# A change to a kernel

A Trainium2 kernel in Tile for eight cores. Each change is traced through the code before it is run; then its result is given, and at the end why.

## The inputs

From the reference program:

~~~python
D_MODEL = 1024
BATCH = 1
SEQ = 512
DEPTH = 2
GRID_W = 64
CTX_LEN = 256
EPS = 1e-6
N_HEADS = 8
N_KV_HEADS = 2
GQA_GROUP = N_HEADS // N_KV_HEADS
HEAD_DIM = 64
AXIS_DIM = HEAD_DIM // 2
ATT_W = N_HEADS * HEAD_DIM
KV_W = N_KV_HEADS * HEAD_DIM
ATT_SCALE = HEAD_DIM ** -0.5
ROPE_THETA = 10000.0
Q_BLOCK = 128
SC_W = 512
CONV_K = 3
HY_W = 512
HY_ORDER = 2
HY_BANDS = 16
HY_EMB = 1 + 2 * HY_BANDS
HY_FH = 64
HY_FAST_DECAY = 0.3
HY_SLOW_DECAY = 1.5
HY_DECAY_TARGET = 1e-2
PEER_HEADS = 8
PEER_NKEYS = 128
PEER_N = PEER_NKEYS * PEER_NKEYS
PEER_DK = 128
PEER_TOPK = 16
PEER_CHUNK = 128
Q0 = 0
K0 = Q0 + ATT_W
V0 = K0 + KV_W
SC0 = V0 + KV_W
HY0 = SC0 + 3 * SC_W
GT0 = HY0 + (HY_ORDER + 1) * HY_W
IN_W = GT0 + 3 * D_MODEL
kernel_name = 'hybrid_attn_conv_hyena_peer_dit'
~~~

The reference program's inputs, by name, type and shape, before any split over the cores:

~~~text
x: bfloat16 [1, 512, 1024]
c: bfloat16 [1, 1024]
ctx: bfloat16 [1, 256, 1024]
c_ctx: bfloat16 [1024]
w_mod: bfloat16 [2, 1024, 6144]
b_mod: bfloat16 [2, 6144]
g_norm1: bfloat16 [2, 1024]
g_norm2: bfloat16 [2, 1024]
w_in: bfloat16 [2, 1024, 6912]
q_gain: bfloat16 [2, 64]
k_gain: bfloat16 [2, 64]
sc_conv_w: bfloat16 [2, 3, 512]
hy_conv_w: bfloat16 [2, 3, 1536]
hy_conv_b: bfloat16 [2, 1536]
hy_w1: bfloat16 [2, 33, 64]
hy_b1: bfloat16 [2, 64]
hy_f1: bfloat16 [2, 64]
hy_w2: bfloat16 [2, 64, 64]
hy_b2: bfloat16 [2, 64]
hy_f2: bfloat16 [2, 64]
hy_w3: bfloat16 [2, 64, 2048]
hy_decay: bfloat16 [2, 2, 512]
hy_bias: bfloat16 [2, 2, 512]
w_br_att: bfloat16 [2, 512, 1024]
w_br_sc: bfloat16 [2, 512, 1024]
w_br_hy: bfloat16 [2, 512, 1024]
w_out: bfloat16 [2, 1024, 1024]
peer_wq: bfloat16 [2, 1024, 1024]
peer_subkeys: bfloat16 [2, 8, 2, 128, 64]
peer_u: bfloat16 [2, 16384, 1024]
peer_v: bfloat16 [2, 16384, 1024]
g_final: bfloat16 [1024]
~~~

## The kernel

This version passes the check below. Parts that the changes do not touch are left out, as marked.

~~~python
import math
import numpy as np
import concourse.bass as bass
from concourse import mybir
F32 = mybir.dt.float32
F16 = mybir.dt.float16
BF16 = mybir.dt.bfloat16
I32 = mybir.dt.int32
AF = mybir.ActivationFunctionType
OP = mybir.AluOpType
AX = mybir.AxisListType
RG = [list(range(8))]
EPS = 1e-6
ALL = ("core_a", "core_b", "hbm")
Q0, K0, V0, SC0, HY0, GT0 = 0, 512, 640, 768, 2304, 3840
def input_shard_spec():
    return {
        "w_mod": (None, None, ALL),
        "b_mod": (None, ALL),
        "peer_u": (None, ALL, None),
        "peer_v": (None, ALL, None),
        "hy_decay": (None, None, ALL),
        "hy_bias": (None, None, ALL),
        "sc_conv_w": (None, None, ALL),
    }
def _dft(L):
    t = np.arange(L)[:, None].astype(np.float64)
    f = (np.arange(L)[None, :] + 0.5) * (2 * np.pi / (2 * L))
    c, s = np.cos(t * f), -np.sin(t * f)
    tc_n = L // 128
    fw = np.stack([c, s], 1).reshape(tc_n, 128, 2, L).transpose(1, 0, 2, 3)
    iv = np.stack([c.T, s.T], 1).reshape(tc_n, 128, 2, L).transpose(1, 0, 2, 3)
    return np.ascontiguousarray(fw).astype(np.float16), np.ascontiguousarray(iv).astype(np.float16)
def _ztab(L):
    t = np.linspace(0.0, 1.0, L, dtype=np.float32)[:, None]
    w = (2.0 * math.pi * np.arange(L, dtype=np.float32)[:, None] / L).astype(np.float32)
    b = np.linspace(1e-4, 15, 16, dtype=np.float32)[None, :]
    z = np.concatenate([t, np.cos(b * w), -np.sin(b * w)], -1)
    return np.ascontiguousarray(z.T).astype(np.float32)
# ... lines 40 to 53 left out
def kernel(tc, ins, outs):
# ... lines 55 to 57 left out
    V, S, G, T = nc.vector, nc.scalar, nc.gpsimd, nc.tensor
    def exch(dst, src, **kw):
        with tc.collective(replica_groups=RG, shared_outs=[dst], sems=1) as cc:
            (sem,) = cc.sems
            inc = cc.remote_dma_broadcast_einops(dst, src, remote_sem=sem, **kw)
            cc.wait_inc(sem, inc, acquire=[dst])
    class Coll:
        def __init__(self, outs, n=None):
            self.cm = tc.collective(replica_groups=RG, shared_outs=outs, sems=n or len(outs))
            self.cc = self.cm.__enter__()
            self.sems = list(self.cc.sems)
        def send(self, dst, src, **kw):
            sem = self.sems.pop(0)
            inc = self.cc.remote_dma_broadcast_einops(dst, src, remote_sem=sem, **kw)
            self.cc.wait_inc(sem, inc, acquire=[dst])
        def close(self):
            assert not self.sems
            self.cm.__exit__(None, None, None)
    from contextlib import ExitStack
    es = ExitStack()
    perm = es.enter_context(tc.tile_pool(name="perm", bufs=1))
    psum = es.enter_context(tc.tile_pool(name="psum", bufs=1, space=bass.MemoryType.PSUM))
    def ps(shape, dt=F32, bufs=8):
        return psum.tile(shape, dt, tag="ps", bufs=bufs, name="ps", padded_shape=None)
    def rsqrt_ip(pool, x, shape, tag):
        y = pool.tile(shape, F32, name=tag + "y", tag=tag + "y")
        t = pool.tile(shape, F32, name=tag + "t", tag=tag + "t")
        y, t = y[:], t[:]
        V.tensor_scalar(out=y.bitcast(I32), in0=x.bitcast(I32), scalar1=-0.5, scalar2=float(0x5F3759DF),
                        op0=OP.mult, op1=OP.add)
        for it in range(2):
            V.tensor_tensor(out=t, in0=y, in1=y, op=OP.mult)
            V.scalar_tensor_tensor(out=t, in0=t, scalar=-0.5, in1=x, op0=OP.mult, op1=OP.mult)
            V.scalar_tensor_tensor(out=y if it < 1 else x, in0=t, scalar=1.5, in1=y, op0=OP.add, op1=OP.mult)
    epsT = perm.tile([128, 2], F32, name="epsT")
    V.memset(epsT[:], EPS)
    def warm_sqrt(after):
        S.activation(epsT[0:1, 1:2], after, AF.Sqrt)
    def rsqrt_mean(dst, src, count):
        S.activation(dst, src, AF.Sqrt, scale=1.0 / count, bias=epsT[0:dst.shape[0], 0:1])
        V.reciprocal(dst, dst)
    rowh = perm.tile([4, 128], BF16, name="rowh")
    for i, nm in enumerate(("hy_b1", "hy_f1", "hy_b2", "hy_f2")):
        G.dma_start(rowh[i:i + 1, :].rearrange("o (l n) -> o l n", l=2), ins[nm].rearrange("(o l) n -> o l n", o=1))
    ident = perm.tile([128, 128], F32, name="ident")
# ... lines 103 to 105 left out
    identb = perm.tile([128, 128], BF16, name="identb")
    V.tensor_copy(identb[:], ident[:])
    identh = perm.tile([128, 128], F16, name="identh")
    V.tensor_copy(identh[:], ident[:])
    onesh = perm.tile([128, 128], F16, name="onesh")
    V.memset(onesh[:], 1.0)
    onesb = perm.tile([128, 128], BF16, name="onesb")
    V.memset(onesb[:], 1.0)
    rows = perm.tile([52, 128], BF16, name="rows")
# ... lines 115 to 118 left out
    iota128 = perm.tile([96, 128], I32, name="iota128")
    iotaX = perm.tile([128, 128, 8], F16, name="iotaX")
    vecs = perm.tile([128, 60], F32, name="vecs")
    w_in_t, wst = {}, {}
    def load_w_in(l, gate=None):
        t = perm.tile([128, 8, 1024], BF16, tag="w_in", name="w_in")
# ... lines 125 to 137 left out
    def load_wqkv(l, dst):
        for i in range(2):
            nc.sync.dma_start(dst[:, 4 * i:4 * i + 4, :],
                              ins["w_in"][l, 512 * i:512 * i + 512, 0:768].rearrange("(k p) n -> p k n", p=128))
        return dst
    def load_wbr(l):
        t = perm.tile([128, 3, 4, 1024], BF16, tag="wbr", name="wbr")
        for i, br in enumerate(("w_br_att", "w_br_sc", "w_br_hy")):
            nc.sync.dma_start(t[:, i], ins[br][l].rearrange("(p q) d -> p q d", q=4))
        return t
    def load_rows(name, l, tag, dst=None):
        if dst is None:
            dst = perm.tile([128, 8, 1024], BF16, tag=tag, name=tag + "r")
        for i in range(2):
            nc.sync.dma_start(dst[:, 4 * i:4 * i + 4, :],
                              ins[name][l, 512 * i:512 * i + 512, :].rearrange("(k p) d -> p k d", p=128))
        return dst
    modT = [perm.tile([128, 48, 2], F32, name=f"modT{l}") for l in range(2)]
    boot = perm.tile([128, 16384], BF16, tag="uT", name="boot")
    wm0 = boot[:, 0:6144].rearrange("p (k n) -> p k n", k=8)
    att_p = {0: tc.tile_pool(name="att0", bufs=1), 1: tc.tile_pool(name="att1", bufs=1)}
    att0 = att_p[0].__enter__()
    own0 = tc.tile_pool(name="own0", bufs=1)
    own0p = own0.__enter__()
    filt0 = tc.tile_pool(name="filt0", bufs=1)
    fp0 = filt0.__enter__()
    zt = fp0.tile([33, 768], F32, name="zt")
    w3b = fp0.tile([128, 512], BF16, name="w3b")
    V.memset(w3b[:], 0.0)
    crow = perm.tile([16, 128], BF16, name="crow")
# ... lines 168 to 172 left out
    xo = perm.tile([128, 1024], BF16, name="xo", tag="ust")
# ... lines 174 to 178 left out
    cT = perm.tile([128, 8, 4], F16, name="cT")
    th = fp0.tile([16, 128], F32, name="th")
    S.activation(th[:], crow[:], AF.Tanh, scale=0.5)
    S.dma_start(zt[:], nc.inline_tensor(np.concatenate([_ztab(512), _ztab(256)], 1), name="zt")[:, :])
    w1b = fp0.tile([33, 2, 64], BF16, name="w1b")
    S.dma_start(w1b[:], ins["hy_w1"].rearrange("l k n -> k l n"))
    w2b = fp0.tile([128, 128], BF16, name="w2b")
# ... lines 186 to 189 left out
    tneg = fp0.tile([128, 6], F32, name="tneg")
    S.dma_start(tneg[:], nc.inline_tensor(np.ascontiguousarray(-tt), name="tneg")[:, :])
    decb = fp0.tile([128, 2, 2, 64], BF16, name="decb")
    S.dma_start(decb[:], ins["hy_decay"][:, :, :].partition_broadcast(128))
    hbias = perm.tile([128, 2, 2, 64], BF16, name="hbias")
    S.dma_start(hbias[:], ins["hy_bias"][:, :, :].partition_broadcast(128))
    sil = fp0.tile([16, 128], F32, name="sil")
    V.tensor_scalar(out=sil[:], in0=th[:], scalar1=1.0, scalar2=0.5, op0=OP.add, op1=OP.mult)
    V.tensor_tensor(out=sil[:], in0=sil[:], in1=crow[:], op=OP.mult)
# ... lines 199 to 202 left out
    V.tensor_tensor(out=cT[:, :, 2:4], in0=cpv, in1=cT[:, :, 0:2], op=OP.subtract)
    def modulation(l, wm):
        mown = perm.tile([128, 6, 2], F32, name=f"mown{l}")
        mall = perm.tile([128, 8, 12], F32, name=f"mall{l}")
# ... lines 207 to 211 left out
        V.tensor_tensor(out=mown[:], in0=mps[:, :, 0:2],
                        in1=vecs[:, 40 + 6 * l:46 + 6 * l].unsqueeze(2).to_broadcast([128, 6, 2]), op=OP.add)
        V.tensor_tensor(out=mown[:], in0=mown[:], in1=mps[:, :, 2:4], op=OP.add)
        exch(mall[:], mown[:].rearrange("p j c -> p (j c)"), repeat="R p f -> S p R f")
        return mall
    def modulation_end(l, mall):
        m = modT[l]
        V.tensor_copy(m[:].rearrange("p (r j) c -> p r (j c)", r=8), mall[:])
        for base, row in ((8, 8 * l), (32, 16 + 8 * l)):
            sl = m[:, base:base + 8, :]
            V.tensor_scalar(out=sl, in0=sl, scalar1=1.0, scalar2=None, op0=OP.add)
            V.tensor_tensor(out=sl, in0=sl, in1=vecs[:, row:row + 8].unsqueeze(2).to_broadcast([128, 8, 2]),
                            op=OP.mult)
# ... lines 225 to 229 left out
    def expand(pool, l, base, n, name, t=None):
        if t is None:
            t = pool.tile([128, 8, 96], F32, name=name, tag=name)
        V.tensor_copy(t[:, :, 0:64], modT[l][:, base:base + 8, 0:1].to_broadcast([128, 8, 64]))
        if n == 96:
            V.tensor_copy(t[:, :, 64:96], modT[l][:, base:base + 8, 1:2].to_broadcast([128, 8, 32]))
        return t
    w1f = fp0.tile([33, 128], F32, name="w1f")
    V.tensor_copy(w1f[:], w1b[:].rearrange("p l n -> p (l n)"))
    w2f = fp0.tile([128, 128], F32, name="w2f")
    V.tensor_copy(w2f[:], w2b[:])
    ff = fp0.tile([128, 4], F32, name="ff")
    for i in range(2):
        V.tensor_scalar(out=ff[:, 2 * i:2 * i + 1], in0=vecs[:, 53 + 2 * i:54 + 2 * i], scalar1=1.0 / (2 * math.pi),
                        scalar2=None, op0=OP.mult)
        V.tensor_tensor(out=ff[:, 2 * i + 1:2 * i + 2], in0=vecs[:, 52 + 2 * i:53 + 2 * i],
                        in1=ff[:, 2 * i:2 * i + 1], op=OP.mult)
    adec = fp0.tile([128, 2, 2, 64], F32, name="adec")
# ... lines 248 to 250 left out
    def const_after(pool, value, src, name):
        c = pool.tile([128, 1], F32, name=name)
        n = src.shape[0]
        if n < 128:
            V.memset(c[:], value)
        V.tensor_scalar(out=c[0:n], in0=src, scalar1=0.0, scalar2=value, op0=OP.mult, op1=OP.add)
        return c[:]
    def filter_taps():
        win = fp0.tile([128, 6, 4, 64], F32, name="win")
# ... lines 260 to 263 left out
        M = 12582912.0
        cur, w = zt, w1f
        for st in range(2):
            u = fp0.tile([128, 768], F32, name="u", tag="u")
# ... lines 268 to 273 left out
            kq = fp0.tile([128, 768], F32, name="kq", tag="kq")
            V.tensor_scalar(out=kq[:], in0=u[:], scalar1=order["mcol"] if st else M, scalar2=None, op0=OP.add)
            V.scalar_tensor_tensor(out=u[:], in0=kq[:], scalar=M, in1=u[:], op0=OP.subtract, op1=OP.subtract)
            hs = fp0.tile([128, 768], F16 if st else F32, name="hs", tag=f"hs{st}")
# ... lines 278 to 322 left out
    def filter_dft(l, L, fw):
        nt = L // 128
        K = perm.tile([128, nt, 3, 2, 64], F32, name=f"K{l}_{L}")
        filt[(l, L)] = K
        rn = rns[(l, L)].unsqueeze(1).to_broadcast([128, 2, 128])
        bias = hbias[:, l].rearrange("p o c -> p (o c)").unsqueeze(1).to_broadcast([128, 2, 128])
        for f2 in range(nt // 2):
            pk = ps([128, 2, 2, 128])
            for fi in range(2):
                f = f2 * 2 + fi
                for ri in range(2):
                    for t in range(nt):
                        T.matmul(pk[:, fi, ri], lhsT=fw[:, t, ri, f * 128:(f + 1) * 128], rhs=abs_[(l, L)][:, ri, t],
                                 start=(t == 0), stop=(t == nt - 1))
            Kf = K[:, 2 * f2:2 * f2 + 2].rearrange("p f i o c -> p f i (o c)")
            for i in range(2):
# ... lines 339 to 343 left out
    xT = perm.tile([128, 8, 96], F32, name="xT")
    def rstd_of(pool, src, n, mid=None, fast=True):
        sq = pool.tile([128, 8, 96], BF16, name="sq", tag="sq")
# ... lines 347 to 354 left out
        r = pool.tile([128, 96], F32, name="rs", tag="rs")
# ... lines 356 to 358 left out
        V.tensor_scalar(out=r[:, 0:n], in0=pr[:, 0:n], scalar1=1.0 / 1024, scalar2=EPS, op0=OP.mult, op1=OP.add)
        rsqrt_ip(pool, r[:, 0:n], [128, n], "rq")
        return r
    def load_cw(l):
        cwr = perm.tile([8, 128], BF16, name="cwr", tag="cwr")
        V.memset(cwr[:], 0.0)
        hw, hb, sw = ins["hy_conv_w"], ins["hy_conv_b"], ins["sc_conv_w"]
        nc.sync.dma_start(cwr[0:3, 0:64], hw[l, :, bass.ds(pid * 64, 64)])
        nc.sync.dma_start(cwr[0:3, 64:128], hw[l, :, bass.ds(512 + pid * 64, 64)])
        nc.sync.dma_start(cwr[3:4, 0:64], hb[l:l + 1, bass.ds(pid * 64, 64)])
        nc.sync.dma_start(cwr[3:4, 64:128], hb[l:l + 1, bass.ds(512 + pid * 64, 64)])
        nc.sync.dma_start(cwr[4:7, 0:64], sw[l])
        nc.sync.dma_start(cwr[4:7, 64:128], hw[l, :, bass.ds(1024 + pid * 64, 64)])
        nc.sync.dma_start(cwr[7:8, 64:128], hb[l:l + 1, bass.ds(1024 + pid * 64, 64)])
        return cwr
    def own_qkv(l, pool, coll, dsts, hi, lo, mid=None, between=None):
        gain = pool.tile([96, 2, 64], BF16, name="gain")
        G.dma_start(gain[:, 0, :], ins["q_gain"][l].partition_broadcast(96))
        G.dma_start(gain[:, 1, :], ins["k_gain"][l].partition_broadcast(96))
        rope = (pool.tile([96, 128], F32, name="rope")[:] if l else boot[0:96, 12032:12288].bitcast(F32)).rearrange(
# ... lines 379 to 382 left out
        def tile_at(o, p, sh, dt, name):
            if l:
                return pool.tile([p] + sh, dt, name=name, tag="sqo" if name == "xw" else name)
            m = int(np.prod(sh)) * (2 if dt == F32 else 1)
            v = boot[0:p, o:o + m].bitcast(dt)
            return v.rearrange("p (a b) -> p a b", a=sh[0]) if len(sh) == 2 else v
        cg = pool.tile([96, 2, 64], F32, name="cg")
        V.tensor_tensor(out=cg[:], in0=gain[:], in1=rope[:, 0:1].to_broadcast([96, 2, 64]), op=OP.mult)
        sg = pool.tile([96, 2, 2, 2, 16], F32, name="sg")
        gsw = gain[:].rearrange("p q (h k c) -> p q h k c", h=2, k=2)
# ... lines 393 to 413 left out
        rs = pool.tile([96, 10], F32, name="rso")
        V.reduce_sum(out=rs[:], in_=sq[:].rearrange("p (h c) -> p h c", c=64), axis=AX.X)
        rsqrt_mean(rs[:], rs[:], 64)
        xn = (pool.tile([96, 640], F32, name="xn")[:] if l else boot[0:96, 10752:12032].bitcast(F32)).rearrange(
            "p (h c) -> p h c", c=64)
        V.tensor_tensor(out=xn[:, 0:8], in0=pq[:].rearrange("p (h c) -> p h c", c=64),
                        in1=rs[:, 0:8].unsqueeze(2).to_broadcast([96, 8, 64]), op=OP.mult)
        V.tensor_tensor(out=xn[:, 8:10], in0=pk[:, 0:128].rearrange("p (h c) -> p h c", c=64),
                        in1=rs[:, 8:10].unsqueeze(2).to_broadcast([96, 2, 64]), op=OP.mult)
# ... lines 423 to 426 left out
        xr = (pool.tile([96, 640], F32, name="xr", tag="GT")[:] if l else boot[0:96, 9216:10496].bitcast(F32)).rearrange(
# ... lines 428 to 431 left out
        for q, (a, b) in enumerate(((0, 8), (8, 10))):
            m = b - a
            V.tensor_tensor(out=xr[:, a:b], in0=xn[:, a:b], in1=cg[:, q:q + 1].to_broadcast([96, m, 64]), op=OP.mult)
            for k in range(2):
                V.tensor_tensor(out=xwv[:, a:b, :, k], in0=xnv[:, a:b, :, 1 - k],
                                in1=sg[:, q, :, k].unsqueeze(1).to_broadcast([96, m, 2, 16]), op=OP.mult)
        V.tensor_tensor(out=xr, in0=xr, in1=xw[:], op=OP.add)
        if mid is not None:
            mid()
        split = lo is not None
        kd, kw = (128, 192) if split else (64, 96)
        sL = tile_at(1792, kd, [8, 64], F16, "sL")
        sC = tile_at(2304, kd, [8, 32], F16, "sC") if split else None
        sK = tile_at(2560, kd, [8, kw], F16, "sK")
        if split:
            G.memset(sK[64:128, :, 96:192], 0.0)
        ptk = ps([64, 2, 96])
        for g in range(2):
            T.transpose(ptk[:, g], xr[:, 8 + g], ident[0:96, 0:96])
        ptq = [ps([64, 4, 96]) for _ in range(2)]
        for g in range(2):
            for i in range(4):
                T.transpose(ptq[g][:, i], xr[:, 4 * g + i], ident[0:96, 0:96])
        skv = sK[:].rearrange("p (g i) t -> p g i t", g=2)
        bc = ptk[:].unsqueeze(2).to_broadcast([64, 2, 4, 96])
        if split:
            khl = pool.tile([64, 2, 2, 96], F16, name="khl")
            S.activation(khl[:, 0], ptk[:], AF.Copy)
            V.tensor_tensor(out=khl[:, 1], in0=ptk[:], in1=khl[:, 0], op=OP.subtract)
            kb = [khl[:, i].unsqueeze(2).to_broadcast([64, 2, 4, 96]) for i in range(2)]
            S.activation(skv[0:64, :, :, 0:96], kb[0], AF.Copy)
            V.tensor_copy(skv[0:64, :, :, 96:192], kb[1])
            V.tensor_copy(skv[64:128, :, :, 0:96], kb[0])
        else:
            S.activation(skv[:], bc, AF.Copy)
        qTL, qTC, kk, vv = dsts
        a2a = {"rearrange": "R p S f -> S p R f"}
        coll.send(kk, sK[:], **a2a)
        for g in range(2):
            pt = ptq[g]
            for dst, a, b in ((sL, 0, 64), (sC, 64, 96)):
                if dst is None:
                    continue
                S.activation(dst[0:64, 4 * g:4 * g + 4], pt[:, :, a:b], AF.Copy)
                if split:
                    V.tensor_tensor(out=dst[64:128, 4 * g:4 * g + 4], in0=pt[:, :, a:b],
                                    in1=dst[0:64, 4 * g:4 * g + 4], op=OP.subtract)
        coll.send(qTL, sL[:], **a2a)
        coll.send(vv, vs[:], rearrange="R (q a) S f -> S (R a) q f", sizes={"a": 16})
        if split:
            coll.send(qTC, sC[:], **a2a)
            order["done"] = sC[:, 7, 31:32]
    def open_start(l, apo):
        hall = perm.tile([128, 8, 8, 96], F16, tag="hall", name="hall")
        if l == 0:
            qTL = apo.tile([128, 8, 64], F16, name="qTL", tag="qTL")[:]
            qTC = apo.tile([128, 8, 32], F16, name="qTC", tag="qTC")[:]
            kk = apo.tile([128, 8, 192], F16, name="kk", tag="kk")[:]
            vv = apo.tile([128, 6, 64], F16, name="vv", tag="vv")[:]
            return hall, (qTL, qTC, kk, vv), Coll([hall[:], qTL, qTC, kk, vv])
        d = perm.tile([128, 3072], F16, tag="K0_512", name="dst1")
        qTL = d[0:64, 0:512].rearrange("p (r t) -> p r t", r=8)
        kk = d[0:64, 512:1280].rearrange("p (r t) -> p r t", r=8)
        vv = d[:, 1280:1664].rearrange("p (q t) -> p q t", q=6)
        return hall, (qTL, None, kk, vv), Coll([hall[:], d[:]], 4)
    def mix(l, apo, ap, hall, qkv, dft, cwr, fillers):
        nown = 96 if l == 0 else 64
        wi = w_in_t[l]
        seqs = [("L", 512, 0, 64, 1)] + ([("C", 256, 64, 96, 0)] if l == 0 else [])
        ysend = apo.tile([64, 8, 2, nown], F16, name="ysend", tag="ysend")
        ysenh = apo.tile([64, 8, nown], F16, name="ysenh", tag="ysenh")
        acc = apo.tile([128, 8, nown], F32, name="macc", tag="macc")
        gsend = apo.tile([128, 8, 3, nown], F16, name="gsend", tag="gsend")
        qTL, qTC, kk, vv = qkv
        split = l == 0
        ko = kk.rearrange("p R (h q a) -> p h q R a", h=2 if split else 1, a=16)
        def attn():
            yield from attend([0, 1, 2, 3], [(0, 4), (4, 6)], [0, 1, 2, 3, 4, 5], ysend[:, :, 0, 0:64])
            if l == 0:
                yield from attend([4, 5], [(4, 6)], [4, 5], ysend[:, :, 0, 64:96])
            mstate["coll"].send(yr[:].rearrange("p q b t -> p q (b t)"), ysend[:].rearrange("p s b t -> p s (b t)"),
                                rearrange="R (a q) S f -> S (R a) q f", sizes={"a": 16})
            for _ in range(3):
                yield
            wbr = wbr_t[l]
            for br in range(2):
                for h in range(2):
                    pm = ps([128, 4, nown])
                    for d4 in range(4):
                        for b in range(4):
                            dc = h * 4 + d4
                            T.matmul(pm[:, d4], lhsT=wbr[:, br, b, dc * 128:(dc + 1) * 128], rhs=yr[:, b, br, :],
                                     start=(b == 0), stop=(b == 3))
                    sl = slice(h * 4, h * 4 + 4)
                    gg = gr[:, sl, br, :]
                    if br == 0:
                        V.scalar_tensor_tensor(out=acc[:, sl], in0=gg, scalar=1.0, in1=pm[:], op0=OP.add, op1=OP.mult)
                    else:
                        tmp = ap.tile([128, 4, nown], F32, name="mtm", tag="mtm")
                        V.scalar_tensor_tensor(out=tmp[:], in0=gg, scalar=1.0, in1=pm[:], op0=OP.add, op1=OP.mult)
                        V.tensor_tensor(out=acc[:, sl], in0=acc[:, sl], in1=tmp[:], op=OP.add)
                    yield
        def attend(qtiles, kranges, ktiles, outs_):
            nk = sum(b - a for a, b in kranges) * 128
            nq = len(qtiles) * 128
            pT = ap.tile([128, 6, 512], F16, name="pT", tag="pT", bufs=1)
            def scores(qt):
                q = (qTL.rearrange("p R t -> p (R t)")[:, qt * 128:qt * 128 + 128] if qt < 4 else
                     qTC.rearrange("p R t -> p (R t)")[:, (qt - 4) * 128:(qt - 3) * 128])
                pss = []
                mx = ap.tile([128, 4], F32, name="mx", tag="mx", bufs=3)
                for i, (k0, k1) in enumerate(kranges):
                    kn = (k1 - k0) * 128
                    pp = ps([128, 512])
                    T.matmul(pp[:, 0:kn], lhsT=q, rhs=ko[:, 0, k0:k1], start=True, stop=not split)
                    if split:
                        T.matmul(pp[:, 0:kn], lhsT=q, rhs=ko[:, 1, k0:k1], start=False, stop=True)
                    V.reduce_max(out=mx[:, i:i + 1], in_=pp[:, 0:kn], axis=AX.X)
                    pss.append(pp)
                return pss, mx
            nxt = scores(qtiles[0])
            yield
            for qi, qt in enumerate(qtiles):
                pss, mx = nxt
                if len(kranges) == 2:
                    V.tensor_tensor(out=mx[:, 0:1], in0=mx[:, 0:1], in1=mx[:, 1:2], op=OP.max)
                V.tensor_scalar(out=mx[:, 2:3], in0=mx[:, 0:1], scalar1=-0.125, scalar2=None, op0=OP.mult)
                sm = ap.tile([128, 4], F32, name="sm", tag="sm", bufs=3)
                P = ap.tile([128, 768], F16, name="P", tag="P", bufs=2)
                o = 0
                for i, (k0, k1) in enumerate(kranges):
                    kn = (k1 - k0) * 128
                    S.activation(P[:, o:o + kn], pss[i][:, 0:kn], AF.Exp, bias=mx[:, 2:3], scale=0.125,
                                 accum_out=sm[:, i:i + 1])
                    o += kn
                if qi + 1 < len(qtiles):
                    nxt = scores(qtiles[qi + 1])
                    yield
                if len(kranges) == 2:
                    V.tensor_tensor(out=sm[:, 0:1], in0=sm[:, 0:1], in1=sm[:, 1:2], op=OP.add)
                V.reciprocal(sm[:, 2:3], sm[:, 0:1])
                V.tensor_scalar(out=P[:, 0:nk], in0=P[:, 0:nk], scalar1=sm[:, 2:3], scalar2=None, op0=OP.mult)
                pt = ps([128, 6, 128], F16)
                n = len(ktiles)
                for i in range(n):
                    T.transpose(pt[:, i], P[:, i * 128:(i + 1) * 128], identh[:])
                V.tensor_copy(pT[:, 0:n, qi * 128:(qi + 1) * 128], pt[:, 0:n])
                yield
            po = ps([64, 512])
            for i, kt in enumerate(ktiles):
                T.matmul(po[:, 0:nq], lhsT=vv[:, kt], rhs=pT[:, i, 0:nq], start=(i == 0), stop=(i == len(ktiles) - 1))
            S.activation(outs_, po[:, 0:nq].rearrange("p (s t) -> p s t", s=8), AF.Copy)
        pcw = ps([128, 8], BF16)
        T.transpose(pcw[:], cwr[:], identb[0:8, 0:8])
        cw = ap.tile([128, 8], F32, name="cw", tag="cw")
        V.tensor_copy(cw[:], pcw[:])
        def conv3(dst, src, w):
            S.activation(dst, src, AF.Identity, scale=cw[:, w + 1:w + 2], bias=cw[:, w + 3:w + 4])
            n = dst.shape[1]
            V.scalar_tensor_tensor(out=dst[:, 1:n], in0=src[:, 0:n - 1], scalar=cw[:, w:w + 1], in1=dst[:, 1:n],
                                   op0=OP.mult, op1=OP.add)
            V.scalar_tensor_tensor(out=dst[:, 0:n - 1], in0=src[:, 1:n], scalar=cw[:, w + 2:w + 3],
                                   in1=dst[:, 0:n - 1], op0=OP.mult, op1=OP.add)
        c2s, sc_done = {}, set()
        def tools(nm, N, t0, t1):
            def tl(shape, dt, name, bufs=1):
                return ap.tile(shape, dt, name=name + nm, tag=name + nm, bufs=bufs)
            def proj(c0):
                pp = ps([128, 512])
                for dc in range(8):
                    T.matmul(pp[:, 0:N], lhsT=wi[:, dc, c0:c0 + 128], rhs=hall[:, :, dc, t0:t1],
                             start=(dc == 0), stop=(dc == 7))
                return pp
            return tl, proj
        def shortc(nm, N, t0, t1):
            tl, proj = tools(nm, N, t0, t1)
            yield
            while not mod_sent:
                yield
            p3 = proj(256)
            cg = tl([64, N], F32, "cg")
            S.activation(cg[:], p3[0:64, 0:N], AF.Copy)
            bg = tl([64, N], F32, "bg")
            S.activation(bg[:], p3[64:128, 0:N], AF.Copy)
            p2 = proj(128)
            s2 = tl([128, N], F32, "s2")
            V.tensor_tensor(out=s2[0:64, :], in0=p2[0:64, 0:N], in1=cg[:], op=OP.mult)
            S.activation(s2[64:128, :], p2[64:128, 0:N], AF.Copy)
            c2 = c2s[nm]
            conv3(c2[:], s2[:], 4)
            yield
            V.tensor_tensor(out=ysend[:, :, 1, t0:t1], in0=c2[0:64, :].rearrange("p (s t) -> p s t", s=8),
                            in1=bg[:].rearrange("p (s t) -> p s t", s=8), op=OP.mult)
            while not started:
                yield
            sc_done.add(nm)
            gates_left.pop()
            if not gates_left:
                hall2 = perm.tile([128, 8, 8, nown], F16, tag="hall", name="hall2")
                coll = Coll([gr[:], yr[:], yrh[:], hall2[:]])
                mstate.update(coll=coll, hall=hall2)
                coll.send(gr[:].rearrange("p r b t -> p r (b t)"), gsend[:].rearrange("p s b t -> p s (b t)"),
                          rearrange="R p S f -> S p R f")
        def convs(nm, N, t0, t1):
            nt = N // 128
            fw, iv = dft[N]
            tl, proj = tools(nm, N, t0, t1)
            c2 = c2s[nm] = tl([128, N], F32, "c2")
            pgs = []
            for b in range(3):
                pgs.append(proj(384 + 128 * b))
                if b:
                    yield
            for b in range(3):
                S.activation(gsend[:, :, b, t0:t1], pgs[b][:, 0:N].rearrange("p (s t) -> p s t", s=8), AF.Tanh,
                             scale=0.5)
            yield
            p1 = proj(0)
            c1 = tl([128, N], F32, "c1")
            conv3(c1[:], p1[:, 0:N], 0)
            yield
            while N not in filt_done[l]:
                yield
            K = filt[(l, N)]
            ptv = ps([128, nt, 128])
            for t in range(nt):
                T.transpose(ptv[:, t], c1[:, t * 128:(t + 1) * 128], ident[:])
            nz = 2 if l == 0 else 1
            zin = tl([128, nt, 2, 64], F16, "zin", 2)
            S.activation(zin[:, :, 0], ptv[:, :, 0:64], AF.Copy)
            if nz == 2:
                V.tensor_tensor(out=zin[:, :, 1], in0=ptv[:, :, 0:64], in1=zin[:, :, 0], op=OP.subtract)
            x1 = tl([128, nt, 64], F32, "x1")
            S.activation(x1[:], ptv[:, :, 64:128], AF.Copy)
            yield
            for o in range(2):
                U = ps([128, nt, 2, 64])
                for f in range(nt):
                    for ri in range(2):
                        for t in range(nt):
                            for z in range(nz):
                                T.matmul(U[:, f, ri], lhsT=fw[:, t, ri, f * 128:(f + 1) * 128],
                                         rhs=zin[:, t, z], start=(t == 0 and z == 0),
                                         stop=(t == nt - 1 and z == nz - 1))
                    if f % 2:
                        yield
                Y = tl([128, nt, 2, 128], F16, "Y")
                V.memset(Y[:, :, :, 0:64], 0.0)
                m1 = tl([128, nt, 2, 64], F32, "s2")
                m2 = tl([128, nt, 2, 64], F32, "cg")
                for ri in range(2):
                    V.tensor_tensor(out=m1[:, :, ri], in0=U[:, :, ri], in1=K[:, :, 0, o], op=OP.mult)
                    V.tensor_tensor(out=m2[:, :, ri], in0=U[:, :, 1 - ri], in1=K[:, :, 2 - ri, o], op=OP.mult)
                V.tensor_tensor(out=Y[:, :, :, 64:128], in0=m1[:], in1=m2[:], op=OP.add)
                yield
                if o == 0:
                    py = ps([128, nt, 64])
                    for t in range(nt):
                        for f in range(nt):
                            for ri in range(2):
                                T.matmul(py[:, t], lhsT=iv[:, f, ri, t * 128:(t + 1) * 128], rhs=Y[:, f, ri, 64:128],
                                         start=(f == 0 and ri == 0), stop=(f == nt - 1 and ri == 1))
                    z1 = tl([128, nt, 64], F32, "z1")
                    V.scalar_tensor_tensor(out=z1[:], in0=py[:], scalar=1.0 / N, in1=x1[:],
                                           op0=OP.mult, op1=OP.mult)
                    zin = tl([128, nt, 2, 64], F16, "zin", 2)
                    S.activation(zin[:, :, 0], z1[:], AF.Copy)
                    if nz == 2:
                        V.tensor_tensor(out=zin[:, :, 1], in0=z1[:], in1=zin[:, :, 0], op=OP.subtract)
                    yield
                else:
                    while nm not in sc_done:
                        yield
                    py = ps([128, 512])
                    for f in range(nt):
                        for ri in range(2):
                            T.matmul(py[:, 0:N], lhsT=Y[:, f, ri, :], rhs=iv[:, f, ri, :],
                                     start=(f == 0 and ri == 0), stop=(f == nt - 1 and ri == 1))
                    V.scalar_tensor_tensor(out=ysenh[:, :, t0:t1],
                                           in0=py[64:128, 0:N].rearrange("p (s t) -> p s t", s=8), scalar=1.0 / N,
                                           in1=c2[64:128, :].rearrange("p (s t) -> p s t", s=8),
                                           op0=OP.mult, op1=OP.mult)
        gr = apo.tile([128, 8, 3, nown], F16, name="gr", tag="gr")
        yr = apo.tile([128, 4, 2, nown], F16, name="yr", tag="yr")
        yrh = apo.tile([128, 4, nown], F16, name="yrh", tag="yrh")
        mstate = {}
        gates_left = list(seqs)
        started = []
        cv = [convs(nm, N, t0, t1) for nm, N, t0, t1, _ in seqs]
        sc = [shortc(nm, N, t0, t1) for nm, N, t0, t1, _ in seqs]
        class run:
            @staticmethod
            def early():
                take(cv[0], 1)
            @staticmethod
            def rest(pre=None):
                started.append(1)
                sub = perm.tile([128, 1024], BF16, tag="ust", name="sub")
                nc.sync.dma_start(sub[:].rearrange("p (h q d) -> p h q d", h=8, q=2),
                                  ins["peer_subkeys"][l].rearrange("h p n d -> n h p d"))
                mstate.update(sub=sub)
                def filters():
                    for g in ([pre] if pre is not None else []) + fillers[:-1]:
                        yield from g
                def late_u():
                    while l == 0 and not filt_done[0]:
                        yield
                    gate = qTC if l == 0 else kk
                    ufill = load_u(l, dft["tile"], gate[0:1, 0, 0:1])
                    mstate.update(ufill=ufill)
                    for _ in range(6 if l else 3):
                        yield
                    for _ in range(NU[l]):
                        next(ufill)
                        yield
                for g in cv[1:]:
                    take(g, 3)
                take(cv[0], 3)
                at = attn()
                fg = filters()
                interleave([at, fg, cv[0], at] + cv[1:] + [fg] + sc + fillers[-1:] + [late_u()])
        return run, (ysenh, gr, yrh, acc, mstate)
    def merge(l, ap, ysenh, gr, yrh, acc, mstate):
        n = 96 if l == 0 else 64
        mstate["coll"].send(yrh[:], ysenh[:], rearrange="R (a q) S f -> S (R a) q f", sizes={"a": 16})
        wo = load_rows("w_out", l, "w_in")
        gt1 = expand(ap, l, GT1, n, "gt1x")
        subv = mstate["sub"][:].rearrange("p (h q d) -> p h q d", h=8, q=2)
        ufill = mstate["ufill"]
        take(ufill, 4)
        wbr = wbr_t[l]
        mm = ap.tile([128, 8, n], F16, name="mm", tag="mm")
        for h in range(2):
            pm = ps([128, 4, n])
            for d4 in range(4):
                for b in range(4):
                    dc = h * 4 + d4
                    T.matmul(pm[:, d4], lhsT=wbr[:, 2, b, dc * 128:(dc + 1) * 128], rhs=yrh[:, b, :],
                             start=(b == 0), stop=(b == 3))
            sl = slice(h * 4, h * 4 + 4)
            tmp = ap.tile([128, 4, n], F32, name="mtmp", tag="mtmp", bufs=2)
            V.scalar_tensor_tensor(out=tmp[:], in0=gr[:, sl, 2, :], scalar=1.0, in1=pm[:], op0=OP.add, op1=OP.mult)
            V.tensor_tensor(out=mm[:, sl], in0=acc[:, sl], in1=tmp[:], op=OP.add)
        wq_t[l] = perm.tile([128, 12288], BF16, tag="wbr", name="wqt")
        load_rows("peer_wq", l, None, wq_t[l][:, 0:8192].rearrange("p (k n) -> p k n", k=8))
        sbd = wq_t[l][:, 8192:10240].rearrange("p (h n) -> p h n", h=8)
        V.memset(sbd, 0.0)
        pst = ps([128, 8, 128], BF16)
        for h in range(8):
            T.transpose(pst[:, h], subv[:, h].rearrange("p a d -> p (a d)"), identb[:])
        V.tensor_copy(sbd[0:64, :, 0:128], pst[0:64])
        V.tensor_copy(sbd[64:128, :, 128:256], pst[64:128])
        pos = [ps([128, 4, n]) for _ in range(2)]
        for h in range(2):
            for d4 in range(4):
                for k in range(8):
                    dc = h * 4 + d4
                    T.matmul(pos[h][:, d4], lhsT=wo[:, k, dc * 128:(dc + 1) * 128], rhs=mm[:, k, :],
                             start=(k == 0), stop=(k == 7))
        for h in range(2):
            sl = slice(h * 4, h * 4 + 4)
            tmp = ap.tile([128, 4, n], F32, name="mtmp", tag="mtmp", bufs=2)
            V.scalar_tensor_tensor(out=tmp[:], in0=pos[h][:], scalar=0.5, in1=gt1[:, sl, 0:n],
                                   op0=OP.mult, op1=OP.mult)
            V.tensor_tensor(out=xT[:, sl, 0:n], in0=xT[:, sl, 0:n], in1=tmp[:], op=OP.add)
        take(ufill, 3)
        return ufill
    def norm_mod(pool, l, sc, sh, n, name, hilo=False, nt_=None):
        if nt_ is None:
            nt_ = pool.tile([128, 3, 8, 96], F32, name="ntmp", tag="GT")
        a = expand(pool, l, sc, n, name + "a", nt_[:, 0])
        b = expand(pool, l, sh, n, name + "b", nt_[:, 1])
        t = nt_[:, 2]
        r = rstd_of(pool, xT[:, :, 0:n], n, lambda: V.tensor_tensor(
            out=t[:, :, 0:n], in0=xT[:, :, 0:n], in1=a[:, :, 0:n], op=OP.mult))
        V.tensor_tensor(out=t[:, :, 0:n], in0=t[:, :, 0:n], in1=r[:, 0:n].unsqueeze(1).to_broadcast([128, 8, n]),
                        op=OP.mult)
        h = pool.tile([128, 8, n], F16, name=name, tag=name)
        if not hilo:
            V.tensor_tensor(out=h[:], in0=t[:, :, 0:n], in1=b[:, :, 0:n], op=OP.add)
            return h
        lo = pool.tile([128, 8, n], F16, name=name + "lo", tag=name + "lo")
        V.tensor_tensor(out=t[:, :, 0:n], in0=t[:, :, 0:n], in1=b[:, :, 0:n], op=OP.add)
        V.tensor_copy(h[:], t[:, :, 0:n])
        V.tensor_tensor(out=lo[:], in0=t[:, :, 0:n], in1=h[:], op=OP.subtract)
        return h, lo
    uT_t, v_t = {}, {}
    NU = {0: 6, 1: 8}
    def load_u(l, st, gate):
        offs = [1024 * i for i in range(6)] + ([14336, 15360] if l else []) + \
            [6144 + 1024 * i for i in range(8 if l else 10)]
        stb = st[:].bitcast(BF16)
        def ld(j, k):
            nc.sync.dma_start(stb[:, offs[j]:offs[j] + 1024 * k].rearrange("p (j d) -> p j d", j=k),
                              ins["peer_u"][l, j * 128:(j + k) * 128, :].rearrange("(j p) d -> p j d", p=128))
        for j in range(0, NU[l], 2):
            G.tensor_copy(stb[0:1, offs[j]:offs[j] + 1], gate)
            ld(j, 2)
        def gen():
            uT = perm.tile([128, 8, 2048], BF16, tag="uT", name="uT")
            uT_t[l] = uT
            for j in range(16):
                if j == NU[l]:
                    for jj in range(j, 16, 2):
                        ld(jj, 2)
                pt = ps([128, 8, 128], BF16)
                for dc in range(8):
                    T.transpose(pt[:, dc], stb[:, offs[j] + dc * 128:offs[j] + (dc + 1) * 128], identb[:])
                if j % 3 == 2:
                    V.tensor_copy(uT[:, :, j * 128:(j + 1) * 128], pt[:])
                else:
                    S.activation(uT[:, :, j * 128:(j + 1) * 128], pt[:], AF.Copy)
                yield
        return gen()
    def load_v(l, gate):
        v = perm.tile([128, 16, 1024], BF16, tag="vt", name="vt")
        for jj in range(4):
            G.tensor_copy(v[0:1, jj * 4, 0:1], gate)
            nc.sync.dma_start(v[:, jj * 4:jj * 4 + 4, :],
                              ins["peer_v"][l, jj * 512:(jj + 1) * 512, :].rearrange("(j p) d -> p j d", p=128))
        v_t[l] = v
    def take(gen, k):
        for _ in range(k):
            next(gen, None)
    def interleave(gens):
        gens = list(gens)
        while gens:
            for g in list(gens):
                try:
                    next(g)
                except StopIteration:
                    gens.remove(g)
    def peer(l, ufill, mstate):
        n = 96 if l == 0 else 64
        hn = n // 4
        with tc.tile_pool(name=f"peer{l}", bufs=1) as pp:
            h2 = norm_mod(pp, l, SC2, SH2, n, "h2")
            hall = mstate["hall"]
            mstate["coll"].send(hall[:].rearrange("p r k t -> p r (k t)"), h2[:].rearrange("p k t -> p (k t)"),
                                repeat="R p f -> S p R f")
            mstate["coll"].close()
            take(ufill, 3)
            wqt = wq_t[l]
            wq = wqt[:, 0:8192].rearrange("p (k n) -> p k n", k=8)
            pw = perm.tile([128, 8192], BF16, tag="w_in", name="pw")
            scr = pp.tile([128, 6144], F32, name="scr", tag="GT")
            sbd = wqt[:, 8192:10240].rearrange("p (h n) -> p h n", h=8)
            qs = pp.tile([128, 8, n], F16, name="qs")
            pqs = [ps([128, 4, n]) for _ in range(2)]
            for h in range(8):
                for k in range(8):
                    T.matmul(pqs[h // 4][:, h % 4], lhsT=wq[:, k, h * 128:(h + 1) * 128], rhs=h2[:, k, :],
                             start=(k == 0), stop=(k == 7))
            for i in range(2):
                S.activation(qs[:, i * 4:i * 4 + 4], pqs[i][:], AF.Copy)
            take(ufill, 16)
            load_v(l, hall[0:1, 0, 0, 0:1])
            emb = scr[0:n, 0:2048]
            for hp in range(4):
                psc = ps([128, 512])
                for i in range(2):
                    h = hp * 2 + i
                    T.matmul(psc[0:n, i * 256:(i + 1) * 256], lhsT=qs[:, h, :], rhs=sbd[:, h, :], start=True, stop=True)
                V.scalar_tensor_tensor(
                    out=emb[:, hp * 512:(hp + 1) * 512].bitcast(I32).rearrange("p (a b) -> p a b", a=4),
                    in0=psc[0:n, :].bitcast(I32).rearrange("p (a b) -> p a b", a=4), scalar=-128,
                    in1=iota128[0:n, :].unsqueeze(1).to_broadcast([n, 4, 128]), op0=OP.bitwise_and, op1=OP.bitwise_or)
            vals = scr[0:n, 2048:2304].rearrange("p (s k) -> p s k", s=16)
            for s_ in range(16):
                e = emb[:, s_ * 128:(s_ + 1) * 128]
                V.max(out=vals[:, s_, 0:8], in_=e)
                V.match_replace(out=e, in_to_replace=vals[:, s_, 0:8], in_values=e, imm_value=-3.0e38)
                V.max(out=vals[:, s_, 8:16], in_=e)
            vflat = scr[0:n, 2048:2304]
            W1 = scr[0:n, 2304:2560].bitcast(I32).rearrange("p (k h a) -> p k h a", k=2, h=8)
            W2 = scr[0:n, 2560:2816].bitcast(I32).rearrange("p (k h a) -> p k h a", k=2, h=8)
            vhp = vals.rearrange("p (h q) a -> p h q a", q=2)
            vI = vflat.bitcast(I32).rearrange("p (h q a) -> p h q a", h=8, q=2)
            V.tensor_scalar(out=W1[:, 1], in0=vI[:, :, 0], scalar1=127, scalar2=7, op0=OP.bitwise_and,
                            op1=OP.logical_shift_left)
            V.tensor_scalar(out=W2[:, 1], in0=vI[:, :, 1], scalar1=127, scalar2=None, op0=OP.bitwise_and)
            d = scr[0:n, 2816:3072].rearrange("p (s k) -> p s k", s=16)
            V.tensor_tensor(out=d, in0=vals, in1=vals[:, :, 0:1].to_broadcast([n, 16, 16]), op=OP.subtract)
            dv = d.rearrange("p (h q) a -> p h q a", q=2)
            D = scr[0:n, 3072:3080]
            Di = scr[0:n, 3080:3088]
            V.tensor_tensor(out=D, in0=dv[:, :, 0, 15], in1=dv[:, :, 1, 15], op=OP.add)
            V.tensor_scalar(out=D, in0=D, scalar1=-1.0 / 32000, scalar2=1e-30, op0=OP.mult, op1=OP.max)
            V.reciprocal(Di, D)
            V.tensor_tensor(out=d, in0=d.rearrange("p (h q) a -> p h (q a)", q=2),
                            in1=Di.unsqueeze(2).to_broadcast([n, 8, 32]), op=OP.mult) if False else \
                V.tensor_tensor(out=dv.rearrange("p h q a -> p h (q a)"), in0=dv.rearrange("p h q a -> p h (q a)"),
                                in1=Di.unsqueeze(2).to_broadcast([n, 8, 32]), op=OP.mult)
            V.tensor_scalar(out=W1[:, 0], in0=dv[:, :, 0], scalar1=32000.0, scalar2=0.0, op0=OP.add, op1=OP.max)
            V.tensor_scalar(out=W2[:, 0], in0=dv[:, :, 1], scalar1=32000.0, scalar2=0.0, op0=OP.add, op1=OP.max)
            cs = scr[0:n, 3088:3888].rearrange("p (k h c) -> p k h c", k=2, h=8)
            cm = cs.rearrange("p k h c -> p (k h) c")
            W1m, W2m = W1.rearrange("p k h a -> p (k h) a"), W2.rearrange("p k h a -> p (k h) a")
            off = 0
# ... lines 931 to 954 left out
            sel = pp.tile([96, 3, 128], F16, name="sel")
# ... lines 956 to 964 left out
            ga = pp.tile([128, 16, 8, n], F16, name="ga")
            def astage():
                for j in range(16):
                    for hf in range(2):
                        pa = ps([128, 4, n])
                        for dc in range(8):
                            T.matmul(pa[:], lhsT=uT[:, dc, j * 128:(j + 1) * 128],
                                     rhs=hall[:, hf * 4:hf * 4 + 4, dc, :], start=(dc == 0), stop=(dc == 7))
                        S.activation(ga[:, j, hf * 4:hf * 4 + 4], pa[:], AF.Gelu)
                        yield
# ... lines 975 to 986 left out
            selT = pp.tile([128, 3, 96], F16, name="selT")
            V.tensor_copy(selT[:, :, 0:n], pse[:, :, 0:n])
            GT = pp.tile([128, 4, 8, 16, hn], F16, name="GT", tag="GT")
            coll = Coll([GT[:]], 4)
            for c in range(4):
                Gs = pw[:, (c % 2) * 3072:(c % 2) * 3072 + 128 * hn].bitcast(F16).rearrange("p (i t) -> p i t", t=hn)
                for b in range(hn // 8):
                    t0 = c * hn + b * 8
                    ab0 = ((c * (hn // 8) + b) % 2) * 2048
                    A_ = wqt[:, 8192 + ab0:8192 + ab0 + 1024].bitcast(F16).rearrange("p (i t) -> p i t", t=8)
                    B_ = wqt[:, 8192 + ab0 + 1024:8192 + ab0 + 2048].bitcast(F16).rearrange("p (i t) -> p i t", t=8)
# ... lines 998 to 1013 left out
            if l == 0:
                load_w_in(1)
                wqkv_t[1] = load_wqkv(1, perm.tile([128, 12288], BF16, tag="wbr", name="wqkv1")[:, 0:6144].rearrange(
# ... lines 1017 to 1021 left out
            fsr = pp.tile([128, 4, 2, 8, 2, n], F16, name="fsr", tag="GT")
            coll = Coll([fsr[:]], 4)
            def reduce_piece(p):
                pf = ps([128, 2, n])
                for r in range(8):
                    T.matmul(pf[:], lhsT=identh[:], rhs=fsr[:, p, 1, r], start=(r == 0), stop=(r == 7))
                sl = slice(p * 2, p * 2 + 2)
                tmp = pp.tile([128, 2, n], F32, name="ptmp", tag="ptmp", bufs=2)
                V.tensor_tensor(out=tmp[:], in0=pf[:], in1=gt2[:, sl, 0:n], op=OP.mult)
                V.tensor_tensor(out=xT[:, sl, 0:n], in0=xT[:, sl, 0:n], in1=tmp[:], op=OP.add)
# ... lines 1032 to 1053 left out
    def dft_tiles(l, t=None):
        if t is None:
            t = perm.tile([128, 16384], F16, tag="vt", name="dftt")
# ... lines 1057 to 1070 left out
    wbr_t, wq_t = {}, {}
    fillers = []
    tail = boot[:, 12288:16384]
    absL = tail[:, 0:2048].bitcast(F16).rearrange("p (i t l c) -> p i t l c", i=2, t=4, c=128)
# ... lines 1075 to 1078 left out
    wb0 = perm.tile([128, 12288], BF16, tag="wbr", name="wm1")
# ... lines 1080 to 1086 left out
    dftt0 = perm.tile([128, 16384], F16, tag="vt", name="dftt")
# ... lines 1088 to 1098 left out
    def open_next(l):
        if l == 0:
            return open_start(1, None)
        yall = perm.tile([64, 8, 1024], BF16, tag="w_in", name="yall")
        return yall, Coll([yall[:]])
    def mod1():
        for _ in range(2):
            yield
        mall = modulation(1, wm1)
        mod_sent.append(1)
        wbr_t[0] = load_wbr(0)
        for _ in range(6):
            yield
        modulation_end(1, mall)
    def gather_h(coll, hall, h):
        coll.send(hall[:].rearrange("p r k t -> p r (k t)"), h.rearrange("p k t -> p (k t)"),
                  repeat="R p f -> S p R f")
    def start_first(apo):
# ... lines 1117 to 1122 left out
        V.tensor_tensor(out=t, in0=xT[:], in1=r0[:].unsqueeze(1).to_broadcast([128, 8, 96]), op=OP.mult)
# ... lines 1124 to 1132 left out
        V.tensor_tensor(out=lo, in0=t, in1=h, op=OP.subtract)
# ... lines 1134 to 1138 left out
        def hook1():
            next(tp)
            filt0.__exit__(None, None, None)
            st["cm"] = tc.tile_pool(name="mix0", bufs=1)
            ap = st["cm"].__enter__()
            fillers = [filter_dft(0, 512, dft0[512][0]), filter_dft(0, 256, dft0[256][0]),
                       filter_dft(1, 512, dft0[512][0]), mod1()]
            st["run"], st["mixed"] = mix(0, apo, ap, hall, dsts, dft0, cwr, fillers)
        def hook2():
            next(tp)
            st["run"].early()
# ... lines 1150 to 1159 left out
    def start_second(apo, ap, dft, cwr, hall, dsts, coll):
        with tc.tile_pool(name="own1", bufs=1) as pool:
            h = norm_mod(pool, 1, SC1, SH1, 96, "h1")
            gather_h(coll, hall, h[:])
            run, mixed = mix(1, apo, ap, hall, dsts, dft, cwr, [])
            own_qkv(1, pool, coll, dsts, h, None, lambda: run.early())
            coll.close()
            wbr_t[1] = load_wbr(1)
        run.rest()
        return mixed
    for l in range(2):
# ... lines 1171 to 1173 left out
        if True:
            if l:
                cwr = load_cw(1)
            if l:
                with tc.tile_pool(name=f"mix{l}", bufs=1) as ap:
                    mixed = start_second(apo, ap, dft, cwr, *nxt)
            else:
                mixed = start_first(apo)
            if l == 0:
                own0.__exit__(None, None, None)
            with tc.tile_pool(name=f"mrg{l}", bufs=1) as ap:
                ufill = merge(l, ap, *mixed)
        att_p[l].__exit__(None, None, None)
        nxt = peer(l, ufill, mixed[-1])
    with tc.tile_pool(name="fin", bufs=1) as fp:
        r = rstd_of(fp, xT[:, :, 0:64], 64)
        yo = fp.tile([128, 8, 64], F32, name="yo")
        V.tensor_tensor(out=yo[:], in0=xT[:, :, 0:64], in1=r[:, 0:64].unsqueeze(1).to_broadcast([128, 8, 64]), op=OP.mult)
        yb = fp.tile([128, 8, 64], BF16, name="yb")
        V.tensor_tensor(out=yb[:], in0=yo[:], in1=vecs[:, 32:40].unsqueeze(2).to_broadcast([128, 8, 64]), op=OP.mult)
# ... lines 1194 to 1196 left out
        yt = fp.tile([64, 1024], BF16, name="yt")
# ... lines 1198 to 1205 left out
~~~

## The check

Each version is built for the chip and then run in the instruction-level simulator with its race detector on. The run must end, and the outputs must be finite and agree with the reference within bounds. A version can fail by a data race, a semaphore race, a deadlock, NaN or inf, wrong values, a read of memory that it has not written, or a refusal by the build. The simulator fills memory that was never written with NaN and refuses most reads of bytes that still belong to an earlier tile. Tile gives a tile its slot at its first write; tiles of one tag take their slots in the order in which the code first writes them, while other ready work may be reordered; a deadlock over slots is found when the kernel is built. The race detector takes semaphore waits and drains, with what follows from them, as order. Queue order serves between TensorE's matmuls and transposes, except in the row-tile case below; on another engine it does not order a compute instruction's write after an earlier compute instruction's read, whatever the distance. It also counts as data races, when nothing orders them, two engines on one PSUM bank and 32-partition quadrant, reads included; two matmuls from different row tiles of one tiling mode into one bank and quadrant; and two Pool instructions in which different Q7 cores both read or both write the same 16 partitions, the cores being counted from each operand's start partition. A wait on an engine's compute instruction covers its earlier compute instructions. Most reads of SBUF or PSUM bytes last written under another tensor's name are refused, padding included.

## Change 1, to the kernel above

~~~diff
--- before.py
+++ after.py
@@ -677,8 +677,8 @@
                         yield
                 Y = tl([128, nt, 2, 128], F16, "Y")
                 V.memset(Y[:, :, :, 0:64], 0.0)
-                m1 = tl([128, nt, 2, 64], F32, "s2")
-                m2 = tl([128, nt, 2, 64], F32, "cg")
+                m1 = tl([128, nt, 2, 64], F32, "m1")
+                m2 = tl([128, nt, 2, 64], F32, "m2")
                 for ri in range(2):
                     V.tensor_tensor(out=m1[:, :, ri], in0=U[:, :, ri], in1=K[:, :, 0, o], op=OP.mult)
                     V.tensor_tensor(out=m2[:, :, ri], in0=U[:, :, 1 - ri], in1=K[:, :, 2 - ri, o], op=OP.mult)
@@ -749,7 +749,10 @@
                 take(cv[0], 3)
                 at = attn()
                 fg = filters()
-                interleave([at, fg, cv[0], at] + cv[1:] + [fg] + sc + fillers[-1:] + [late_u()])
+                if l:
+                    interleave([cv[0], at, at] + sc + [late_u()])
+                else:
+                    interleave([at, fg, cv[0], at] + cv[1:] + [fg] + sc + fillers[-1:] + [late_u()])
         return run, (ysenh, gr, yrh, acc, mstate)
     def merge(l, ap, ysenh, gr, yrh, acc, mstate):
         n = 96 if l == 0 else 64
~~~

### Trace

1. The hunks.
 - Hunk 1: in `convs`, `m1` and `m2` leave tags "s2"+nm and "cg"+nm (shared with `shortc`) for tags "m1"+nm and "m2"+nm, bufs=1, in pool `ap`. Shapes stay [128, nt, 2, 64] F32.
 - Hunk 2: in `rest`, for l=1 the interleave list becomes `[cv[0], at, at] + sc + [late_u()]`; l=0 keeps its list. PSUM tag "ps", `mstate["coll"]`, `ysend` and the dft tile are reached by this order.

2. Hunk 1, bytes. Both new tiles are written by `V.tensor_tensor` for ri=0 and 1 before `in0=m1[:], in1=m2[:]` reads them, so no byte is read unwritten. The o=1 tiles come after the o=0 sum, the last reader, so one slot suffices. `s2` and `cg` keep their slots for `shortc`. Growth per partition: L (nt=4) 2 × 2048, C (nt=2) 2 × 1024, so 6144 B in mix0 and 4096 B in mix1.

3. Hunk 2, list contents. For l=1 `seqs` holds only L, so `cv[1:]` is empty; `mix(1, ..., [])` makes `fillers` empty, and `pre` is None. The dropped `fg` would yield nothing. `at` standing twice is harmless: a second `next` on a finished generator raises StopIteration and removes the other entry.

4. Could `attn` reach `mstate["coll"].send(yr...)` before `shortc` creates it? `attend` with four query tiles yields 8 times, so the send falls in the 9th `next`, round 5. `shortc` yields in round 1, projects in round 2 (`mod_sent` was filled in layer 0), and in round 3 writes `ysend[:, :, 1]`, makes `Coll` and sends `gr`. Round 3 precedes round 5, and `gsend` was filled by `take(cv[0], 3)`. Closed.

5. Does `cv[0]` run too early? Rounds 1 to 8: ptv; U f=0,1; U f=2,3; Y/m1/m2; py and z1; U; U; Y. Round 9 passes `while nm not in sc_done`, set in round 3, and reads `c2`, written in round 2. `filter_dft` is partly left out, but `filter_dft(1, 512, ...)` belongs to layer 0's fillers, exhausted there.

6. PSUM slots: between yields at most two score tiles and one U are live; `shortc` adds p3 and p2, giving five of eight. No slot cycle follows.

7. Does `late_u` overwrite tables still in use? `load_u` loads offsets 0..6143 and 14336..16383 at once; 6144..14335 waits for `j == NU[l]`, the ninth `next`. `late_u` makes eight, so the rest comes in `merge`. Where fw and iv lie is in left-out lines of `dft_tiles`; round 1 was also the old round for the first loads, before later table reads.

8. Space, the remaining question: do 6144 B fit in layer 0? The Trainium skill gives 224 KiB per partition less 16 KiB of descriptor scratch, about 208 KiB = 212992 B. Open together while mix0 lives: perm, att0, own0 (exited only after `start_first`) and mix0.
 - perm, small constants (epsT 32, rowh 256, ident 512, five 256 B tiles 1280, iota128 512, iotaX 2048, vecs 256): 4896.
 - perm, large: w_in 16384, wbr 24576, uT 32768, vt 32768, hall 12288: 118784.
 - perm, rest: modT 768, crow 256, ust 2048, cT 64, hbias 512, mown 128, mall 768, K0_512 6144, K0_256 3072, K1_512 6144, xT 3072, cwr 256: 23232. Printed perm total: 146912.
 - att0: qTL 1024, qTC 512, kk 3072, vv 768, ysend 3072, ysenh 1536, macc 3072, gsend 4608, gr 4608, yr 1536, yrh 768: 24576.
 - mix0 before: pT 6144, mx 96, sm 96, P 3072, cw 32, mtm 1536, L set (cg, bg, s2, c2, c1, zin, Y at 2048; x1, z1 at 1024) 16384, C set 8192: 35552.

9. Old sum: 146912 + 24576 + 35552 = 207040, 5952 B below the limit. The new sum is 213184, already 192 B above 212992, with own0 at zero. If `own_qkv` draws on own0 (its call for l=0 is in left-out lines of `start_first`), gain 256, cg 512, sg 512, rso 64 and khl 768 add 2112: the old total becomes 209152, which fits, and the new one 215296, 2304 B over. Any unseen tile only adds.

10. Is mix0 perhaps opened after something large closes? `hook1` runs `filt0.__exit__` before opening mix0, and filt0 is excluded above; perm and att0 stay open. In layer 1, nown=64 shrinks att1 and no C set exists, so mix1 is easier.

11. Weighing: ordering, values and PSUM slots hold in the new layer-1 order. The own tags cost 6 KiB in layer 0, where printed tiles alone pass the usable partition. The expected first failure is the build running out of SBUF for mix0; the margin depends on the exact usable size, which the skill gives as approximate.

Verdict before the run: the build refuses it (chance of passing: 12 in 100).

### Result

The version was refused by the build.

~~~text
ValueError: Not enough space for pool "mix0" with 40.71875 kb per partition, max_allocated=0 in MemoryType.SB. There was 35.625 kb per partition left
Pool allocated at kernel.py:1265
~~~

## Trying a fix

Steps 8 and 9 found this: the message's 40.71875 kb is the old 35552 B of mix0 plus the 6144 B of the four new slots, against 35.625 kb left. The repair must find m1 and m2 slots that are neither new nor shared with shortc.

~~~diff
--- before.py
+++ after.py
@@ -678,10 +678,10 @@
                 Y = tl([128, nt, 2, 128], F16, "Y")
                 V.memset(Y[:, :, :, 0:64], 0.0)
-                m1 = tl([128, nt, 2, 64], F32, "m1")
-                m2 = tl([128, nt, 2, 64], F32, "m2")
+                m1 = tl([128, nt, 2, 64], F32, "c1")
                 for ri in range(2):
                     V.tensor_tensor(out=m1[:, :, ri], in0=U[:, :, ri], in1=K[:, :, 0, o], op=OP.mult)
-                    V.tensor_tensor(out=m2[:, :, ri], in0=U[:, :, 1 - ri], in1=K[:, :, 2 - ri, o], op=OP.mult)
-                V.tensor_tensor(out=Y[:, :, :, 64:128], in0=m1[:], in1=m2[:], op=OP.add)
+                    m2 = tl([128, nt, 64], F32, "z1")
+                    V.tensor_tensor(out=m2[:], in0=U[:, :, 1 - ri], in1=K[:, :, 2 - ri, o], op=OP.mult)
+                    V.tensor_tensor(out=Y[:, :, ri, 64:128], in0=m1[:, :, ri], in1=m2[:], op=OP.add)
                 yield
                 if o == 0:
~~~

c1 is last read by the transposes before m1, and z1 is dead before the second order's m2, so both slots are free in code order and of equal size. mix0 returns to 34.71875 kb, and mix1 gains nothing, which matters because own1 is opened beside it. The sums are the same arithmetic. Remaining risk: the new layer-1 interleave meets the detector for the first time; its rounds differ little from the old ones. Chance of passing: 88 in 100.

The patched version passed the check.

The run confirms that the patch cures the fault and that the layer-1 interleave passes; it was not run on a chip. Given up are the tags `"m1"` and `"m2"`: with one `"z1"` slot, the second `ri` product waits for the first sum. "The repair must find m1 and m2 slots that are neither new nor shared" is too strong: freeing 5216 B elsewhere would also make `mix0` fit. No other printed place needs mending.

## Why change 1 failed

The rule that decides the case comes from the message: a pool is refused when the sum of its tags' slots exceeds what the other open pools leave. Before the change, borrowing the slots of `shortc`'s `"s2"` and `"cg"` kept `mix0` 928 B below that limit. The new interleave order plays no part in the refusal.

On a chip. The build refuses this version, so no program exists and nothing reaches a chip.

The trace in hindsight. The trace's forecast of a refusal was right, and steps 8 and 9 decided it. Step 9's overrun of 192 B, or 2304 B with own0's printed tiles, is a lower bound as it says; the real one is 5216 B, so left-out tiles hold the rest, if 212992 B is the limit. Placing those tiles in own0 rests on left-out lines of `start_first`, and step 7 leans on left-out lines of `dft_tiles`. The refusal settles the outcome that step 11 left open over the approximate usable size; the message does not give that size itself. The orders that steps 4 to 7 closed were not run in the refused version; the patched version keeps the new interleave list and passes.

To carry over. When a change gives tiles tags of their own instead of borrowed ones, add the new slots over every name suffix and buffer, and compare the pool's new total with what the other open pools leave at that moment.
